# A change to a kernel

A Trainium2 kernel in raw Bass. Each change is traced through the code before it is run; then its result is given, and at the end why.

## The inputs

From the reference program:

~~~python
D_MODEL = 1024
BATCH = 1
SEQ = 512
DEPTH = 1
CHUNK = 64
Q_BLOCK = 128
NORM_EPS = 1e-6
MASK_VALUE = -1e30
TINY = 1e-30
MIX_WIDTH = D_MODEL
HGRN_HEADS = 4
HGRN_WIDTH = MIX_WIDTH // 4
HGRN_KEY_DIM = HGRN_WIDTH // HGRN_HEADS
HGRN_VAL_DIM = HGRN_WIDTH // HGRN_HEADS
POOL_WINDOWS = (2, 4, 8, 16)
POOL_GROUPS = len(POOL_WINDOWS)
POOL_WIDTH = MIX_WIDTH // 4
POOL_GROUP_DIM = POOL_WIDTH // POOL_GROUPS
FOX_HEADS = 8
FOX_WIDTH = MIX_WIDTH // 2
FOX_HEAD_DIM = FOX_WIDTH // FOX_HEADS
IN_WIDTHS = (HGRN_WIDTH, HGRN_WIDTH, HGRN_WIDTH, HGRN_WIDTH,
             POOL_WIDTH, POOL_WIDTH,
             FOX_WIDTH, FOX_WIDTH, FOX_WIDTH, FOX_WIDTH, FOX_HEADS)
IN_WIDTH = int(sum(IN_WIDTHS))
IN_SPLIT_POINTS = tuple(int(v) for v in np.cumsum(IN_WIDTHS)[:-1])
RWKV_HEAD = 64
RWKV_HEADS = D_MODEL // RWKV_HEAD
RWKV_DIM = RWKV_HEADS * RWKV_HEAD
DECAY_LORA = 64
ICLR_LORA = 64
GATE_LORA = 160
GN_EPS = 64e-5
RWKV_COLS = sum(RWKV_SPLIT)
NSA_HEAD = 64
CONV_W = 3
def setup_inputs(seed=0):
    out = dict(first_inputs(seed))
    for name, value in second_inputs(seed + 1).items():
        if name != "x":
            out[name + "_2"] = value
    return out
def setup_inputs(seed=0):
    import zlib
    import numpy as np
    out = dict(_drawn_inputs(seed))
    spreads = {}
    factors = {'rwkv_a0_2': 2.791, 'rwkv_ln_b_2': 4.801, 'cmp_pos_k_2': 8.0, 'ffn_conv_b_2': 4.124}
    for name, (base, spread) in spreads.items():
        noise = np.random.default_rng([zlib.crc32(name.encode()), seed]).standard_normal(out[name].shape)
        drawn = base * np.exp(spread * noise) if base else spread * noise
        out[name] = __import__('jax').numpy.asarray(drawn.astype(out[name].dtype))
    for name, factor in factors.items():
        out[name] = (out[name] * factor).astype(out[name].dtype)
    return out
~~~

## The kernel

This version passes the check below. Parts that the changes do not touch are left out, as marked.

~~~python
import concourse.bass as bass
from concourse import mybir
from contextlib import ExitStack
FP32 = mybir.dt.float32
FP32R = mybir.dt.float32r
ALU = mybir.AluOpType
ACT = mybir.ActivationFunctionType
AX = mybir.AxisListType
P = 128
T = 512
TT = T // P
D = 1024
# ... lines 13 to 56 left out
def build_program(nc, d, x_saved, fc_saved, out):
    with ExitStack() as ctx:
# ... lines 59 to 154 left out
        lo_wa, lo_g1, lo_g2 = view(at, T), view(at + 512, T), view(at + 1024, T)
        at += 1536
        lora_w, g2_a, g2_b = view(at, D), view(at + 1024, D), view(at + 2048, D)
# ... lines 158 to 178 left out
        both = (slice(0, DH), slice(DH, P))
# ... lines 180 to 198 left out
        g_q, t3_q = (b_h.rearrange("p n t -> p (n t)"), k_h.rearrange("p n t -> p (n t)"))
        g_q, t3_q = (x.rearrange("p (c x) -> p c x", c=TT) for x in (g_q, t3_q))
# ... lines 201 to 297 left out
            jobs(("p1", name), TT if name in ("i", "v") else 1)
            if name in LEVEL_AFTER:
                jobs(("hl", LEVEL_AFTER[name]), 4 if LEVELS[LEVEL_AFTER[name]] == 64 else 2)
            if name in STATE_AFTER:
                jobs(("hs", STATE_AFTER[name]), 1)
            if name == "i":
                jobs("hk", 2)
        first_of_all_banks = total[0]
        attention_jobs("fox", FOX_HEADS * TT // 4, True)
        jobs("y1", 8)
        jobs("n2", KT)
        jobs("lora", 3)
        J = {}
        def job(*key):
            J[key] = total[0]
            total[0] += 1
        def twice(q, *kinds):
            for kind in kinds:
                for n in range(2):
                    job(q, kind, n)
        for q in range(4):
            if q == 0:
                job(q, "k", 0)
            twice(q, "decay", "a")
            job(q, "k", 1)
            job(q, "r", 0)
            job(q, "ss")
            job(q, "r", 1)
            twice(q, "kk")
            job(q, "v", 0)
            if q:
                twice(q - 1, "out")
            job(q, "v", 1)
            twice(q, "tb", "tk", "low")
            for c in range(TT):
                for x in range(2):
                    job(q, "gram", c, x)
            twice(q, "tv")
            job(q, "bonus")
            for lev, kinds in enumerate((("pa", "pb"), ("pa", "pb", "pd"), ("pa", "pd"))):
                for g in range(2):
                    for kind in kinds:
                        job(q, kind, g, lev)
            for g in range(2):
                job(q, "pd", g, 3)
                job(q, "x0", g)
            for g in range(2):
                job(q, "mx", g)
                job(q, "mu", g, 0)
            twice(q, "ta")
            for g in range(2):
                job(q, "my", g, 0)
# ... lines 350 to 356 stand in the diff
                job(q, "w", c)
# ... lines 358 to 364 stand in the diff
            job(q, "st")
        jobs("kcvc", 4)
        twice(3, "out")
        for n in range(8):
            job("q", n)
            for key in ((), ("hidden", 0), ("hidden", 1), ("blocks", 0), ("blocks", 1), ("gates", 0), ("gates", 1), ())[n:n + 1]:
                if key:
                    job(*key)
        job("cs", 0)
        def block_jobs(i):
            for m in range(3):
                job("cv", i, m)
            if i < TT - 1:
                job("cs", i + 1)
        jobs("ks", 2)
        block_jobs(0)
        jobs("vs", 4)
        block_jobs(1)
        jobs("kw", 2)
        block_jobs(2)
        jobs("vw", 4)
        block_jobs(3)
        attention_jobs("nsa", NSA_HEADS * TT // 2)
        jobs("merge", 32)
        jobs("y2", 8)
        jobs("n3", KT)
        jobs("ff", 44)
        jobs("y3", 8)
        def ra(q, kind, n=0):
            return J[q, kind, n]
        full = [sem(f"bank_full{b}") for b in range(BANKS)]
        free = [sem(f"bank_free{b}") for b in range(BANKS)]
        def bank_use(j):
            if j < first_of_all_banks:
                return j % FEW_BANKS, j // FEW_BANKS
            b, n = (j - first_of_all_banks) % BANKS, (j - first_of_all_banks) // BANKS
            return b, n + ((first_of_all_banks - b + FEW_BANKS - 1) // FEW_BANKS if b < FEW_BANKS else 0)
        def ps(j):
            return bank[bank_use(j)[0]][:, :]
        def wait_full(eng, j):
            b, n = bank_use(j)
            eng.wait_ge(full[b], n + 1)
        def wait_read(eng, j):
            b, n = bank_use(j)
            eng.wait_ge(free[b], n + 1)
        def claim(pe, j):
            b, n = bank_use(j)
            if n:
                pe.wait_ge(free[b], n)
            elif b >= FEW_BANKS:
                pe.wait_ge(sem("hg_taken"), b - FEW_BANKS + 1)
        def cols(w, a, b):
# ... lines 417 to 423 left out
        def add_use(loads, k, width, cuts, releases):
# ... lines 425 to 428 left out
            for (ks, cs), (how, value) in zip(cuts, releases):
# ... lines 430 to 434 left out
                if how == "job":
                    piece_of[value] = p
                    use_of[value] = n
        def channels(job, *loads, apart=1):
            width = sum(src.shape[2] for _, src in loads)
            cuts = [(slice(0, KT), slice(a, min(a + P, width))) for a in range(0, width, P)]
            add_use(loads, KT, width, cuts, [("job", job + apart * n) for n in range(len(cuts))])
        def tokens(job, w, a, width, rows=D, by_tile=False):
# ... lines 443 to 445 left out
            while k < rows // P:
                nk = min(2 * per_piece, rows // P - k)
                src = w[k * P:(k + nk) * P, a:a + width].rearrange("(k p) c -> p k c", p=P)
                cuts = [(slice(x, x + per_piece), slice(0, width)) for x in range(0, nk, per_piece)]
                ends = []
                for n in range(len(cuts)):
                    if k + (n + 1) * per_piece + held >= rows // P:
                        ends.append(("job", job + TT - 1))
# ... lines 454 to 458 left out
            for i in range(TT - 1):
                piece_of[job + i] = piece_of[job + TT - 1]
# ... lines 461 to 513 left out
        def wait_released(eng, p):
            how, value = released[p]
            if how == "job":
# ... lines 517 to 538 left out
        L_RW = plan_loads("rwkv", [(lora_w, d["c_lora_w"]), (g2_a, d["rwkv_g2_2"][0:128, :]),
                                   (g2_b[96:128], d["rwkv_g2_2"][128:160, :]),
# ... lines 541 to 562 left out
        def fox_quad(k):
            i, units = tile_of(k), []
            for tile in (2 * (k // TT), 2 * (k // TT) + 1):
                for x in range(2):
                    half, h = slice(x * DH, x * DH + DH), 2 * tile + x
# ... lines 568 to 570 left out
        def nsa_quad(k):
            p, i, units = k // TT, tile_of(k), []
            for keys, v in ((k_s, v_s), (k_w, v_w)):
                for x in range(2):
                    half, g = slice(x * DH, x * DH + DH), 2 * (p // 4) + x
# ... lines 576 to 597 left out
        def _(sp):
# ... lines 599 to 631 left out
            for i in range(TT):
                for hf in range(2) if i == TT - 1 else (None,):
                    part = slice(0, D) if hf is None else slice(512 * hf, 512 * hf + 512)
# ... lines 635 to 638 left out
        def _(pe):
            def mm(o, w, x, first=True, last=True):
                return pe.matmul(o, w, x, start=first, stop=last)
            def fill(j, ins):
                ins.then_inc(full[bank_use(j)[0]], 1)
            def transposes(j, tiles, width=P):
                claim(pe, j)
                for i, t in enumerate(tiles):
                    ins = pe.transpose(ps(j)[:, i * P:(i + 1) * P], t, ident)
                fill(j, ins)
            def mm3(o, w, x, first, last):
                mm(o, w[0], x[0], first, False)
                mm(o, w[0], x[1], False, False)
                return mm(o, w[1], x[0], False, last)
# ... lines 653 to 658 left out
            def to_channels(j, x, turned=None):
                w = take_piece()
                claim(pe, j)
# ... lines 662 to 666 left out
                fill(j, ins)
            def to_tokens(j0, x, width, ready=None, by_tile=False):
                k0, kt = 0, x[0].shape[1]
                while k0 < kt:
# ... lines 671 to 678 left out
                    for i, m in order:
                        if k0 == 0:
                            claim(pe, j0 + i)
# ... lines 682 to 686 left out
                        if k0 + nk * (m + 1) == kt:
                            fill(j0 + i, ins)
# ... lines 689 to 691 left out
            def norm(n, xn):
                first = FEW_BANKS if n == 0 else KT
                for ks in (range(first), range(first, KT)):
                    for i in range(TT):
                        pe.wait_ge(sem("norm_scaled"), TT * n + i + 1)
                        for k in ks:
                            j = base["n%d" % (n + 1)] + k
                            if i == 0:
                                claim(pe, j)
                            ins = pe.transpose(ps(j)[:, i * P:(i + 1) * P], xn[:, i, k * P:(k + 1) * P], ident)
                            if i == TT - 1:
                                fill(j, ins)
            def attend(name, between=()):
                order = base[name]
                done, quads, quad, probs, pt = ATT[name]
                def scores(s, b):
# ... lines 708 to 710 left out
                    for x in range(2):
                        if b == 0 or not shared(s):
                            claim(pe, order["S", s, 2 * b + x])
                    for x in range(2):
                        q, keys, _ = quad(s)[2 * b + x]
                        j = order["S", s, 2 * b + x]
                        ins = mm(ps(j)[:, at_:at_ + w], q, keys, True, name == "nsa")
                        if last and name == "nsa":
                            fill(j, ins)
                    if name == "fox":
                        for x in range(2):
                            j = order["S", s, 2 * b + x]
                            ins = mm(ps(j)[:, at_ + w - P:at_ + w], ident_r, mask_r, False, True)
                            if last:
                                fill(j, ins)
# ... lines 726 to 730 left out
                for s in range(quads + 3):
# ... lines 732 to 737 left out
                    if s >= 3:
# ... lines 739 to 743 left out
                        claim(pe, j)
                        units = quad(k)
                        for b in range(2):
                            for n in range(tile_of(k) + 1):
                                for x in range(2):
                                    ins = mm(ps(j)[x * DH:x * DH + DH, b * P:(b + 1) * P], units[2 * b + x][2][n],
                                             pt[:, (4 * k + 2 * b + x) % 8, n * P:(n + 1) * P], n == 0, n == tile_of(k))
                        pe.wait_ge(sem("factors_ready"), done + k + 1)
                        for b in range(2):
                            for x in range(2):
                                ins = mm(ps(j)[x * DH:x * DH + DH, 256 + b * P:256 + (b + 1) * P],
                                         across(factors(k)[:, 2 * b + x:2 * b + x + 1]), ident)
                        fill(j, ins)
# ... lines 757 to 764 left out
            def level_products(i):
# ... lines 766 to 771 left out
                if LEVELS[i] != 64:
                    j = base["hl", i]
                    for x in range(2):
                        claim(pe, j + x)
                    for c in range(TT):
                        for n in range(2):
                            at_ = (2 * c + n) * DH
                            for x in range(2):
                                half = slice(x * DH, x * DH + DH)
                                for z in range(2):
                                    tok = slice(c * P + z * DH, c * P + z * DH + DH)
                                    ins = mm(ps(j + x)[z * DH:z * DH + DH, at_:at_ + DH], k[half, n, tok], q[half, n, tok])
                                if c == TT - 1 and n == 1:
                                    fill(j + x, ins)
                    return
                for pair in range(2):
                    j = base["hl", i] + 2 * pair
                    for x in range(2):
                        claim(pe, j + x)
                    for m in range(4):
                        c, n = 2 * pair + m // 2, m % 2
                        for x in range(2):
                            half = slice(x * DH, x * DH + DH)
                            tok = slice(c * P, (c + 1) * P)
                            ins = mm(ps(j + x)[:, m * P:(m + 1) * P], k[half, n, tok], q[half, n, tok])
                            if m == 3:
                                fill(j + x, ins)
            for name in P1:
# ... lines 800 to 810 left out
                if name in STATE_AFTER:
# ... lines 812 to 817 left out
                    claim(pe, j)
                    for n in range(2):
                        ch = slice(n * P, (n + 1) * P)
                        ins = mm(ps(j)[:, ch], hk_keys[:, n, c, :], hv_tok[:, c, ch])
                    fill(j, ins)
# ... lines 823 to 826 left out
            for n in range(2):
                for c in range(TT):
                    tok = slice(c * P, (c + 1) * P)
                    if c:
                        mm(bank[6 + n][:, tok], hg_state[:, c - 1, n, :], hg_q[:, n, tok], True, False)
                    for x in range(2):
                        ins = mm(bank[6 + n][x * DH:x * DH + DH, tok],
# ... lines 834 to 836 left out
            def by_head(j, src):
                claim(pe, j)
                for c in range(TT):
                    for n in range(2):
                        ins = mm(ps(j)[:, 4 * c + 2 * n:4 * c + 2 * n + 2], src[:, n, c * P:(c + 1) * P], head_sel)
                fill(j, ins)
            def spread(j, scale, n):
                claim(pe, j)
                for c in range(TT):
                    for x in range(2):
                        at_ = 4 * c + 2 * n + x
                        ins = mm(ps(j)[x * DH:x * DH + DH, c * P:(c + 1) * P], across(scale[:, at_:at_ + 1]), ident)
                fill(j, ins)
            def hg_squares():
# ... lines 851 to 853 left out
                for c in range(2):
                    j = fox["pool", c]
                    claim(pe, j)
                    fill(j, mm(ps(j), pool_w[:, c, :], pool_s[:, c, 16:528]))
            def hg_spread():
                pe.wait_ge(sem("hg_scale"), 1)
                for n in range(2):
                    spread(fox["spread", n], hg_stat, n)
            for name in P1:
                if name[0:2] in ("qc", "kc"):
                    wait_read(pe, base["p1", name])
            for i in range(TT):
                wait_read(pe, base["p1", "v"] + i)
            pe.wait_ge(sem("mask_ready"), 1)
            attend("fox", (hg_squares, hg_spread))
            project_out("y1", (mix_hi, mix_lo), "mix_lo")
            norm(1, norm_2)
            for n in range(3):
                to_channels(base["lora"] + n, h_both, None if n else "n2")
            to_channels(J[0, "k", 0], h_both)
            have(pe, "rwkv")
            pe.wait_ge(sem("lora_ready"), 1)
            heads = [(n, x, 2 * n + x, both[x]) for n in range(2) for x in range(2)]
            def plain(t):
                return lambda z, c, h: t[both[z], c, h, :]
            def b_gram(z, c, h):
                return gram_a(z)[both[z], c, h, :]
            def pair_of_tiles(j, g, w, x):
                left, right = (t if t is b_gram else plain(t) for t in (w, x))
                claim(pe, j)
                for c in (2 * g, 2 * g + 1):
                    for h in range(4):
                        at_ = (4 * (c % 2) + h) * DH
                        for z in range(2):
                            ins = mm(ps(j)[both[z], at_:at_ + DH], left(z, c, h), right(z, c, h))
                fill(j, ins)
            def values_of_keys(j, g):
                claim(pe, j)
                for c in (2 * g, 2 * g + 1):
                    for h in range(4):
                        at_ = (4 * (c % 2) + h) * DH
                        for z in range(2):
                            other = both[1 - z]
                            ins = mm(ps(j)[both[z], at_:at_ + DH], gram_a(z)[other, c, h, :], uv[other, z, c, h * DH:(h + 1) * DH])
                fill(j, ins)
            def turned(j, g, w):
                claim(pe, j)
                for c in (2 * g, 2 * g + 1):
                    for h in range(4):
                        at_ = (4 * (c % 2) + h) * DH
                        for z in both:
                            ins = mm(ps(j)[z, at_:at_ + DH], w[z, c, h, :], ident[z, z])
                fill(j, ins)
            def rwkv_out(q):
# ... lines 908 to 913 stand in the diff
                return ins
            for q in range(4):
                for kind, half in (("decay", slice(0, 64)), ("a", slice(64, 128))):
                    for n in range(2):
                        j = J[q, kind, n]
                        c0 = (2 * q + n) * P
                        claim(pe, j)
                        fill(j, mm(ps(j), lora_w[half, c0:c0 + P], lo_wa[half, :]))
                to_channels(J[q, "k", 1], h_both)
                to_channels(J[q, "r", 0], h_both)
                pe.wait_ge(sem("kk_squares"), 2 * (q + 1))
                by_head(J[q, "ss"], t1_q)
                to_channels(J[q, "r", 1], h_both)
                w_v = take_piece()
                claim(pe, J[q, "v", 0])
                some_channels(J[q, "v", 0], w_v, range(3))
                pe.wait_ge(sem("kk_scale"), q + 1)
                for n in range(2):
                    spread(J[q, "kk", n], kk_stat, n)
                fill(J[q, "v", 0], some_channels(J[q, "v", 0], w_v, range(3, KT)))
                if q:
                    rwkv_out(q - 1)
                to_channels(J[q, "v", 1], h_both)
                pe.wait_ge(sem("operands_ready"), 2 * q + 1)
                for kind, src in (("tb", b_h), ("tk", k_h)):
                    for n in range(2):
                        transposes(J[q, kind, n], [src[:, n, i * P:(i + 1) * P] for i in range(TT)])
                pe.wait_ge(sem("operands_ready"), 2 * (q + 1))
                for x in range(2):
                    claim(pe, J[q, "low", x])
                for c in range(TT):
                    for n in range(2):
                        at_ = (2 * c + n) * DH
                        for x in range(2):
                            for z in both:
                                tok = slice(c * P + z.start, c * P + z.stop)
                                ins = mm(ps(J[q, "low", x])[z, at_:at_ + DH], a_r[both[x], n, c, 0, z], b_h[both[x], n, tok])
                            if c == TT - 1 and n == 1:
                                fill(J[q, "low", x], ins)
                for c in range(TT):
                    for x in range(2):
                        claim(pe, J[q, "gram", c, x])
                    for n in range(2):
                        for m, src in enumerate((b_h, k_h)):
                            for x in range(2):
                                j = J[q, "gram", c, x]
                                for z in range(2):
                                    at_ = 256 * n + P * z
                                    tok = slice(c * P + z * DH, c * P + z * DH + DH)
                                    ins = mm(ps(j)[both[z ^ m], at_:at_ + P], src[both[x], n, tok], a_r[both[x], n, c, :, both[z]])
                                if n == 1 and m == 1:
                                    fill(j, ins)
                pe.wait_ge(sem("mixed"), 3 + 6 * (q + 1))
                for n in range(2):
                    transposes(J[q, "tv", n], [v_q[:, n, c * P:(c + 1) * P] for c in range(TT)])
                by_head(J[q, "bonus"], t1_q)
                for g in range(2):
                    pe.wait_ge(sem("powers_started"), 2 * q + g + 1)
                    for c in (2 * g, 2 * g + 1):
                        for x in range(2):
                            wait_read(pe, J[q, "gram", c, x])
                    pair_of_tiles(J[q, "pa", g, 0], g, b_gram, pw_even)
                    pair_of_tiles(J[q, "pb", g, 0], g, pw_even, b_gram)
                for g in range(2):
                    wait_read(pe, J[q, "pa", g, 0])
                    wait_read(pe, J[q, "pb", g, 0])
                    pair_of_tiles(J[q, "pa", g, 1], g, pwt, pw_odd)
                    pair_of_tiles(J[q, "pb", g, 1], g, pw_odd, pwt)
                    pe.wait_ge(sem("inv_started"), 2 * q + g + 1)
                    pair_of_tiles(J[q, "pd", g, 1], g, pw_odd, invt)
                for g in range(2):
                    wait_read(pe, J[q, "pa", g, 1])
                    wait_read(pe, J[q, "pb", g, 1])
                    pair_of_tiles(J[q, "pa", g, 2], g, pwt, pw_even)
                    wait_read(pe, J[q, "pd", g, 1])
                    pair_of_tiles(J[q, "pd", g, 2], g, pw_even, invt)
                pe.wait_ge(sem("v_centred"), q + 1)
                for g in range(2):
                    wait_read(pe, J[q, "pa", g, 2])
                    wait_read(pe, J[q, "pd", g, 2])
                    pair_of_tiles(J[q, "pd", g, 3], g, pw_odd, invt)
                    values_of_keys(J[q, "x0", g], g)
                for g in range(2):
                    wait_read(pe, J[q, "pd", g, 3])
                    turned(J[q, "mx", g], g, invt)
                    pe.wait_ge(sem("between_ready"), 4 * q + g + 1)
                    pair_of_tiles(J[q, "mu", g, 0], g, e_m[0], invt)
                for n in range(2):
                    transposes(J[q, "ta", n], [a_r[:, n, c, 0, :] for c in range(TT)])
                for g in range(2):
                    wait_read(pe, J[q, "mx", g])
                    wait_read(pe, J[q, "mu", g, 0])
                    pair_of_tiles(J[q, "my", g, 0], g, inv, mid)
                    pair_of_tiles(J[q, "mz", g], g, mid, inv)
                for g in range(2):
# ... lines 1009 to 1021 stand in the diff
                    pair_of_tiles(J[q, "my", g, 1], g, inv, mid)
                for n in range(2):
                    wait_read(pe, J[q, "ta", n])
                for c in range(TT):
                    if c % 2 == 0:
                        wait_read(pe, J[q, "my", c // 2, 1])
                        wait_read(pe, J[q, "x0", c // 2])
                    j = J[q, "w", c]
                    claim(pe, j)
                    for h in range(4):
                        for z in both:
                            ins = mm(ps(j)[z, h * P:(h + 1) * P], invt[z, c, h, :], x_a[z, c, h, :])
                    fill(j, ins)
                for kind in ("tb", "tk"):
                    for n in range(2):
                        wait_read(pe, J[q, kind, n])
                for g in range(2):
                    for z in range(2):
                        claim(pe, J[q, "e", g, z])
                    for c in (2 * g, 2 * g + 1):
                        wait_read(pe, J[q, "w", c])
                        for n in range(2):
                            at_ = 256 * n + P * (c % 2)
                            for z in range(2):
                                j = J[q, "e", g, z]
                                for x in range(2):
                                    h = 2 * n + x
                                    ins = mm(ps(j)[both[x], at_:at_ + P], w_k[both[z], c, h, :], keys_and_reads(z, c, h))
                                if c == 2 * g + 1 and n == 1:
                                    fill(j, ins)
                for z in range(2):
                    claim(pe, J[q, "s", z])
                for c in range(TT):
                    for n in range(2):
                        at_ = P * 2 * n + DH * c
                        for z in range(2):
                            j = J[q, "s", z]
                            for x in range(2):
                                ch = slice((2 * n + x) * DH, (2 * n + x + 1) * DH)
                                ins = mm(ps(j)[both[x], at_:at_ + DH], bk_tok[:, z, c, ch], uv[:, z, c, ch])
                            if c == TT - 1 and n == 1:
                                fill(j, ins)
                if q < 3:
                    w_next = take_piece()
                    claim(pe, J[q + 1, "k", 0])
                o = {}
                for x in range(2):
                    claim(pe, J[q, "y", x])
                    for c in range(TT):
                        for n in range(2):
                            o[c, n, x] = ps(J[q, "y", x])[:, (2 * c + n) * DH:(2 * c + n + 1) * DH]
                for c in range(TT):
                    for n, x, h, _ in heads:
                        for z in range(2):
                            ins = mm(o[c, n, x][both[z]], gram_r(z)[:, c, h, :], uv[:, z, c, h * DH:(h + 1) * DH], c == 0 and n == 0,
                                     False)
                ins.then_inc(sem("y_started"), 1)
                st = J[q, "st"]
                claim(pe, st)
                if q < 3:
                    some_channels(J[q + 1, "k", 0], w_next, (0,))
                for z in range(2):
                    wait_read(pe, J[q, "s", z])
                def state_before(m):
                    return s_part[:, 0, :, 0, :] if m == 1 else s_all[:, m - 2]
                def y_of_states(ms):
                    for n in range(2):
                        for x in range(2):
                            for m in ms:
                                c, z = m // 2, m % 2
                                ins = mm(o[c, n, x][both[z]], a_r[both[x], n, c, 1, both[z]], state_before(m)[both[x], n, :],
                                         False, m >= 6 and n == 1)
                            if ms[-1] == 7 and n == 1:
                                fill(J[q, "y", x], ins)
                for m in range(1, 8):
                    c, z = m // 2, m % 2
                    wait_read(pe, J[q, "e", c // 2, z])
                    if m == 7:
                        wait_read(pe, st)
                    elif m > 1:
                        pe.wait_ge(sem("state_ready"), 5 * q + m - 1)
                    if m < 7:
                        for n in range(2):
                            for x in both:
                                ins = mm(ps(st)[x, n * DH:(n + 1) * DH], m_all[x, z, n, c, :], state_before(m)[x, n, :])
                        if m < 6:
                            ins.then_inc(sem("state_full"), 1)
                        else:
                            fill(st, ins)
                    if m == 1:
                        pe.wait_ge(sem("y_started"), q + 1)
                    if m in (3, 5, 7):
                        y_of_states((1, 2, 3) if m == 3 else (m - 1, m))
                    if q < 3 and m < 7:
                        some_channels(J[q + 1, "k", 0], w_next, (m,))
                if q < 3:
                    fill(J[q + 1, "k", 0], some_channels(J[q + 1, "k", 0], w_next, (7,)))
            for n in range(4):
                to_channels(base["kcvc"] + n, h_both)
            rwkv_out(3)
            def hidden(m):
# ... lines 1123 to 1127 left out
                claim(pe, j)
                for t in range(16):
                    ins = mm(ps(j)[:, 0:5 * CMP_N], w1[:, t, :], x[:, :, t % 8, t // 8:t // 8 + CMP_N], t == 0, t == 15)
                fill(j, ins)
            def block_keys():
                j = J["blocks", 0]
                pe.wait_ge(sem("hidden_ready"), 1)
                claim(pe, j)
                fill(j, mm(ps(j)[0:64, 0:128], w2k, hid_k.rearrange("p g n -> p (g n)")))
            def block_tokens():
                j = J["blocks", 1]
                pe.wait_ge(sem("hidden_ready"), 2)
                claim(pe, j)
                for y in range(2):
                    ins = mm(ps(j)[:, y * DH:(y + 1) * DH], hid2[:, y, :], w2v)
                fill(j, ins)
            def gate_channels():
                j = J["gates", 0]
                pe.wait_ge(sem("gate_lo"), 1)
                claim(pe, j)
# ... lines 1148 to 1150 left out
                fill(j, ins)
            def gate_tokens():
                j = J["gates", 1]
                wait_read(pe, J["gates", 0])
                claim(pe, j)
                for i in range(TT):
                    ins = mm(ps(j)[:, 48 * i:48 * i + 48], gates_raw[0:48, i * P:(i + 1) * P], ident[0:48, 0:48])
                fill(j, ins)
# ... lines 1159 to 1169 left out
            def block_scores(i):
                j = J["cs", i]
                claim(pe, j)
                for p in range(8):
                    ins = mm(ps(j)[:, p * DH:(p + 1) * DH], q_n[:, p, i * P:(i + 1) * P], k_bd[:, p // 4, :])
                fill(j, ins)
            def block_values(i):
# ... lines 1177 to 1179 left out
                for m in range(2):
                    claim(pe, J["cv", i, 1 + m])
                for b in range(4):
                    for m, half in enumerate(both):
                        ins = mm(ps(J["cv", i, 1 + m])[:, b * P:(b + 1) * P], v_bd[half, b // 2, :],
                                 c_pt[half, i % 2, b * P:(b + 1) * P])
                        if b == 3:
                            fill(J["cv", i, 1 + m], ins)
# ... lines 1188 to 1220 left out
        def _(act):
# ... lines 1222 to 1231 left out
            def copy_out(j, o, scale=1.0, width=512, parts=slice(0, P)):
                wait_full(act, j)
                read(j, run(o, ps(j)[parts, 0:width], ACT.Copy, scale=scale))
# ... lines 1235 to 1308 left out
            for name in P1:
# ... lines 1310 to 1325 left out
                elif kind == "i":
                    for i in range(TT):
                        copy_out(j + i, hv_tok[:, i, :], width=256)
                elif kind == "u":
                    copy_out(j, u_b[:, n, :])
                elif kind == "qc":
                    copy_out(j, q_c[:, n, :], scale=-DH ** -0.5)
                elif kind == "kc":
                    copy_out(j, k_c[:, n, :])
# ... lines 1335 to 1337 left out
                else:
                    for i in range(TT):
                        copy_out(j + i, v_c[:, i, :])
# ... lines 1341 to 1356 left out
                elif name == "i":
                    for n in range(2):
                        copy_out(base["hk"] + n, hk_tok[:, n, :])
# ... lines 1360 to 1425 left out
            run(lo_g1, lo_g1, ACT.Sigmoid)
            run(lo_g2, lo_g2, ACT.Sigmoid).then_inc(sem("lora_ready"), 1)
# ... lines 1428 to 1430 left out
            def to_pair(j, g, o):
                copy_out(j, o[:, 2 * g:2 * g + 2].rearrange("p c h x -> p (c h x)"))
            def rwkv_out(q):
                for n in range(2):
                    copy_out(J[q, "out", n], oa_t[:, 2 * q + n, :])
# ... lines 1436 to 1447 left out
            for q in range(4):
# ... lines 1449 to 1452 left out
                        read(j, run(dst[:, n, :], ps(j), ACT.Sigmoid, bias=params(bias, 2 * q + n)))
                act.wait_ge(sem("mixed"), 3 + 6 * q + 1)
                run(t1_q[:, 0, :], k_q[:, 0, :], ACT.Square, scale=params("k_k", 2 * q)).then_inc(sem("kk_squares"), 1)
                mix_of(q, "k", 1)
                stream_to(J[q, "r", 0])
                act.wait_ge(sem("mixed"), 3 + 6 * q + 2)
                run(t1_q[:, 1, :], k_q[:, 1, :], ACT.Square, scale=params("k_k", 2 * q + 1)).then_inc(sem("kk_squares"), 1)
                act.wait_ge(sem("decay_sums"), q + 1)
                run(pi_q, b_q, ACT.Exp, bias=stat[:, 33:34], scale=-LOG_DECAY)
                run(pp_q, pp_q, ACT.Exp, bias=stat[:, 32:33], scale=LOG_DECAY)
                run(last_p, b_q.rearrange("p n (c t) -> p (n c) t", t=CHUNK)[:, :, CHUNK - 1], ACT.Exp, scale=LOG_DECAY)
                run(pm_q, b_q, ACT.Exp, bias=stat[:, 32:33], scale=LOG_DECAY).then_inc(sem("decays_ready"), 1)
                mix_of(q, "r", 0)
                stream_to(J[q, "r", 1])
                if q:
                    root("gn", q - 1, stat[:, 56:72], stat[:, 56:72])
                wait_read(act, J[q, "ss"])
                run(kk_stat, kk_stat, ACT.Sqrt).then_inc(sem("kk_root"), 1)
                mix_of(q, "r", 1)
                mix_of(q, "v", 0)
                stream_to(J[q, "v", 1])
                if q:
                    rwkv_out(q - 1)
                mix_of(q, "v", 1)
                if q:
                    act.wait_ge(sem("gates_ready"), q)
                for m, kind in enumerate(("tb", "tk", "tv")):
                    for n in range(2):
                        j, ch = J[q, kind, n], slice(n * P, (n + 1) * P)
                        wait_full(act, j)
                        src = ps(j).rearrange("p (c x) -> p c x", c=TT)
                        if kind == "tv":
                            ins = run(v_tok[:, :, ch], src, ACT.Copy)
                        else:
                            for z in range(2):
                                ins = run(bk_tok[both[z ^ m], z, :, ch], src[both[z]], ACT.Copy)
                        read(j, ins)
                for lev in range(3):
                    for g in range(2):
                        to_pair(J[q, "pa", g, lev], g, pw_even if lev == 1 else pw_odd)
                    if lev == 0:
                        stream_to(ra(q + 1, "k") if q < 3 else base["kcvc"])
                for g in range(2):
                    to_heads(J[q, "x0", g], x_a[:, 2 * g:2 * g + 2, :, 0:DH].rearrange("p c h v -> p (c h) v"))
                for g in range(2):
                    to_pair(J[q, "mx", g], g, inv)
                    to_pair(J[q, "mu", g, 0], g, mid)
                for n in range(2):
                    j = J[q, "ta", n]
                    wait_full(act, j)
                    read(j, run(x_a[:, :, 2 * n:2 * n + 2, DH:P],
                                ps(j).rearrange("p (c x k) -> p c x k", c=TT, x=2), ACT.Copy))
# ... lines 1505 to 1511 stand in the diff
                    src = ps(j).rearrange("p (h x) -> p h x", h=4)
                    run(w_k[:, c], src[:, :, DH:P], ACT.Copy)
# ... lines 1514 to 1519 stand in the diff
                    stream_to(J[q + 1, "k", 1])
                for x in range(2):
                    wait_read(act, J[q, "y", x])
                run(sq_q, y_q, ACT.Square).then_inc(sem("gn_squared"), 1)
            act.wait_ge(sem("gates_ready"), 4)
            root("gn", 3, stat[:, 56:72], stat[:, 56:72])
            for m, dst in enumerate((xk, xv)):
                for n in range(2):
                    j = base["kcvc"] + 2 * m + n
                    stream_to(j)
                    wait_full(act, j)
                    halves_ = (slice(0, DH), slice(DH, P))
                    for x, src in enumerate(halves_):
                        by_block = ps(j)[src, :].rearrange("p (m t y) -> p y t m", t=8, y=2)
                        for y, half in enumerate(halves_):
                            ins = run(dst[half, 2 * n + x], by_block[:, y], ACT.Copy)
                    read(j, ins)
            rwkv_out(3)
            def gelu(m):
                act.wait_ge(sem("gelu_arg"), m + 1)
                run(hs, h2, ACT.Sigmoid, scale=1.5957691216057308).then_inc(sem("gelu_sig"), 1)
            for n in range(8):
                if n in (2, 3):
                    gelu(n - 2)
                stream_to(J["q", n])
                if n == 3:
                    have(act, "nsa")
                    hi_of("gate", gl_hi, gl_w)
                copy_out(J["q", n], q_n[:, n, :], scale=-DH ** -0.5)
                if n == 3:
                    j = J["blocks", 0]
                    wait_full(act, j)
                    act.wait_ge(sem("keys_zero"), 1)
                    for g in range(4):
                        x = g % 2
                        ins = run(k_bd[x * DH:x * DH + DH, g // 2, x * 32:x * 32 + 32], ps(j)[0:64, g * 32:(g + 1) * 32],
                                  ACT.Copy, scale=-1.0)
                    read(j, ins)
                if n == 5:
                    wait_full(act, J["gates", 0])
                    read(J["gates", 0], run(gates_raw[0:48, :], ps(J["gates", 0])[0:48, :], ACT.Copy))
            j = J["gates", 1]
            wait_full(act, j)
            read(j, run(gates.rearrange("p i b h -> p i b h"), ps(j)[:, 0:192].rearrange("p (i h b) -> p i b h", i=TT, h=16),
                        ACT.Sigmoid))
            def keys_out(name, k):
                for m in range(2):
                    j = base[name] + m
                    stream_to(j)
                    copy_out(j, k[:, m, :])
            def block_exp(i):
                act.wait_ge(sem("cmp_shifted"), i + 1)
                run(c_sc[:, i % 2, :], c_sc[:, i % 2, :], ACT.Exp).then_inc(sem("cmp_exp"), 1)
            def block_out(i):
                if i >= 2:
                    wait_full(act, J["cv", i - 2, 2])
                copy_out(J["cv", i, 0], c_pt[:, i % 2, :])
# ... lines 1577 to 1580 left out
            def values_out(name, v):
                stream_to(base[name])
                for i in range(TT):
                    copy_out(base[name] + i, v[:, i, :], width=256)
# ... lines 1585 to 1632 left out
            for n in range(11):
                for m in range(4):
# ... lines 1635 to 1638 left out
                    copy_out(base["ff"] + u, ff_pad[:, u % 4, 2:514])
# ... lines 1640 to 1657 left out
        def _(pool):
# ... lines 1659 to 1672 left out
            for c in range(2):
                a, b = pool_pad[:, c], pool_s[:, c]
                after(pool.tensor_tensor(b[:, 16:528], a[:, 16:528], a[:, 15:527], ALU.add))
                if c == 0:
                    up = slice(64, 128)
# ... lines 1678 to 1687 left out
            pool.memset(g2_b[0:96, :], 0.0)
            have(pool, "rwkv")
            def scale_output(q):
                pool.wait_ge(sem("gates_ready"), q + 1)
                pool.wait_ge(sem("y_scaled"), q + 1)
                after(pool.tensor_tensor(y_q, y_q, g_q, ALU.mult))
                pool.tensor_tensor(y_q, y_q, t3_q, ALU.add).then_inc(sem("rwkv_o_ready"), 1)
            for q in range(4):
# ... lines 1696 to 1704 left out
                for g in range(2):
# ... lines 1706 to 1708 left out
                    two = slice(2 * g, 2 * g + 2)
# ... lines 1710 to 1731 left out
                after(pool.tensor_tensor(t3_q, t3_q, g_q, ALU.mult))
                pool.tensor_tensor(g_q, g_q, over(ln_q[:, 0, :], TT), ALU.mult).then_inc(sem("gates_ready"), 1)
            scale_output(3)
        @block.vector
        def _(dve):
# ... lines 1737 to 1781 left out
            def residual(name, n, y, gain, done, xn=None):
                def with_gain(j, i, part):
                    return tt(y[:, i, part], ps(j), gain[:, part], ALU.mult)
                lo, hi = slice(0, 512), slice(512, D)
# ... lines 1786 to 1792 left out
                for i in range(TT + 1):
                    if i < TT:
# ... lines 1795 to 1800 left out
                        for part in (lo, hi) if xn is None and i == TT - 1 else (slice(0, D),):
# ... lines 1802 to 1863 left out
            def level_take(i):
# ... lines 1865 to 1877 left out
                for x in range(2):
# ... lines 1879 to 1883 left out
                    for z in range(2):
                        part = slice(z * DH, z * DH + DH)
# ... lines 1886 to 1968 left out
            def fox_finish(k, j):
                tiles, tok = slice(2 * (k // TT), 2 * (k // TT) + 2), slice(tile_of(k) * P, (tile_of(k) + 1) * P)
                o = mix_t[:, 4 + 2 * (k // TT):6 + 2 * (k // TT), tok]
                two = ps(j).rearrange("p (m b t) -> p m b t", m=2, b=2)
                m = mark(tt(o, two[:, 0], silu_gc[:, tiles, tok], ALU.mult))
# ... lines 1974 to 2024 left out
            for n, o in enumerate((lo_wa, lo_g1, lo_g2)):
# ... lines 2026 to 2046 left out
            for q in range(4):
# ... lines 2048 to 2157 left out
                for g in range(2):
                    two = slice(2 * g, 2 * g + 2)
# ... lines 2160 to 2358 left out
def _constants():
# ... lines 2360 to 2388 left out
    tok = (np.arange(TT)[None, :, None] * P + np.arange(P)[:, None, None]).astype(f)
    seen = (16 * n + 31 <= tok) & (n < CMP_N)
    slopes = 2.0 ** (-8.0 * np.arange(1, 17) / 16)
    bias = -slopes.astype(f)[None, None, :, None] * (tok - (16 * n + 15.5).astype(f))[:, :, None, :]
# ... lines 2393 to 2398 left out
def _layouts(a):
# ... lines 2400 to 2423 left out
    for g in range(4):
        s = slice((g % 2) * DH, (g % 2) * DH + DH)
# ... lines 2426 to 2456 left out
~~~

## The check

Each version is built for the chip and then run in the instruction-level simulator with its race detector on. The run must end, and the outputs must be finite and agree with the reference within bounds. A version can fail by a data race, a semaphore race, a deadlock, NaN or inf, wrong values, a read of memory that it has not written, or a refusal by the build. The simulator fills memory that was never written with NaN and refuses most reads of bytes that still belong to an earlier tile.

## Change 1, to the kernel above

~~~diff
--- before.py
+++ after.py
@@ -350,7 +350,6 @@
                 job(q, "mz", g)
             for g in range(2):
                 job(q, "mu", g, 1)
-                job(q, "g", g)
             for g in range(2):
                 job(q, "my", g, 1)
             for c in range(TT):
@@ -358,7 +357,9 @@
             for g in range(2):
                 for z in range(2):
                     job(q, "e", g, z)
+            job(q, "g", 0)
             twice(q, "s")
+            job(q, "g", 1)
             if q < 3:
                 job(q + 1, "k", 0)
             twice(q, "y")
@@ -908,6 +909,14 @@
                 pe.wait_ge(sem("rwkv_o_ready"), q + 1)
                 for n in range(2):
                     transposes(J[q, "out", n], [y_q[:, c, n * P:(n + 1) * P] for c in range(TT)])
+            def gates_part(q, g):
+                j = J[q, "g", g]
+                claim(pe, j)
+                for c in range(2):
+                    tok = slice((2 * g + c) * P, (2 * g + c + 1) * P)
+                    mm(ps(j)[:, c * 256:(c + 1) * 256], lo_g1[:, tok], g2_a[:, 256 * q:256 * q + 256], True, False)
+                    ins = mm(ps(j)[:, c * 256:(c + 1) * 256], lo_g2[:, tok], g2_b[:, 256 * q:256 * q + 256], False, True)
+                fill(j, ins)
             def some_channels(j, w, ks):
                 for k in ks:
                     ins = mm3(ps(j), [v[:, k, :] for v in w], [v[:, k, :] for v in h_both], k == 0, k == KT - 1)
@@ -1009,13 +1018,6 @@
                     wait_read(pe, J[q, "my", g, 0])
                     pe.wait_ge(sem("between_ready"), 4 * q + g + 3)
                     pair_of_tiles(J[q, "mu", g, 1], g, e_m[1], invt)
-                    j = J[q, "g", g]
-                    claim(pe, j)
-                    for c in range(2):
-                        tok = slice((2 * g + c) * P, (2 * g + c + 1) * P)
-                        mm(ps(j)[:, c * 256:(c + 1) * 256], lo_g1[:, tok], g2_a[:, 256 * q:256 * q + 256], True, False)
-                        ins = mm(ps(j)[:, c * 256:(c + 1) * 256], lo_g2[:, tok], g2_b[:, 256 * q:256 * q + 256], False, True)
-                    fill(j, ins)
                 for g in range(2):
                     wait_read(pe, J[q, "mu", g, 1])
                     wait_read(pe, J[q, "mz", g])
@@ -1505,7 +1507,6 @@
                 phase_loads(act, "ln", L_LN[q])
                 for g in range(2):
                     to_pair(J[q, "mu", g, 1], g, mid)
-                    copy_out(J[q, "g", g], g_q[:, 2 * g:2 * g + 2, :].rearrange("p c x -> p (c x)"))
                 for c in (0, 2):
                     j = J[q, "w", c]
                     wait_full(act, j)
@@ -1514,6 +1515,8 @@
                     for z in range(2):
                         ins = run(uv[both[z], z, c].rearrange("p (h v) -> p h v", h=4), src[both[z], :, 0:DH], ACT.Copy)
                     read(j, ins)
+                for g in range(2):
+                    copy_out(J[q, "g", g], g_q[:, 2 * g:2 * g + 2, :].rearrange("p c x -> p (c x)"))
                 y_out(q)
                 if q < 3:
                     mix_of(q + 1, "k", 0)
~~~

### Trace

1. The hunks, in order.
   - 350: removes `job(q, "g", g)` from the `mu` level 1 loop, so every later job number of that q moves down by two.
   - 358: adds `job(q, "g", 0)` before `twice(q, "s")` and `job(q, "g", 1)` after it. This changes which PSUM bank g, s, the next q's k 0, y and st use.
   - 908: adds the PE helper `gates_part(q, g)`. It claims the bank, does four matmuls from `lo_g1`, `lo_g2`, `g2_a`, `g2_b`, then `fill(j, ins)`.
   - 1009: removes the same seven lines from the PE loop over g that issues `mu` level 1.
   - 1505: removes ACT's `copy_out(J[q, "g", g], g_q...)` after `to_pair(J[q, "mu", g, 1], g, mid)`.
   - 1514: adds the same copy on ACT in its own loop, after the loop over `c in (0, 2)` and before `y_out(q)`.

2. Job numbers. Let E be the number of `e` (0,0) for a q below 3. Before E stand the four `w` jobs, E-4 to E-1. After the change:
   - e: E to E+3
   - g 0: E+4
   - s: E+5 and E+6
   - g 1: E+7
   - next q's k 0: E+8
   - y: E+9 and E+10
   - st: E+11
   - next q's `decay` 0: E+12

   The total per q is unchanged: two jobs removed, two added. `J` is keyed by name, so readers and writers still agree on the number. `jobs` that follow the rwkv part keep their numbers.

3. Banks. PSUM has 8 banks, and the Trainium skill's PSUM page gives the same count. The line that sets `BANKS` is left out. If it is 8, a job j takes the bank of j-8 in this part, by `(j - first_of_all_banks) % BANKS`. Then g 0 follows w 0, s 0 follows w 1, s 1 follows w 2, g 1 follows w 3, k 0 follows e (0,0), y 0 and y 1 follow e (0,1) and e (1,0), and st follows e (1,1). The next `decay` 0 follows g 0. `claim` waits on `free[b]` at n for each, so reuse is guarded wherever the claim is issued. The count and the wait come from the same `bank_use`.

4. The semaphore counts of one bank. `fill` increments `full[b]` once per job. `wait_full` asks for n + 1, and `claim` asks `free[b]` for n. The scheme holds only if every numbered job is filled once and read once. Question: does each g job still get its fill?

5. The helper's body is in order as text. For g = 0 it covers tokens 0 to 255 in two chunks of 128, each writing 256 columns: 512 fp32, one full bank. `start` is True on the first matmul of each half and False on the second. The second half's start clears the has_written bits of the whole bank, but the first half's pair is already finished by then, and clearing bits does not clear data. The operands are the ones the removed block used. Nothing is wrong inside the body.

6. Where is it called? The PE stream of q after the change is traced through the printed lines.
   - The `mu` level 1 loop has `wait_read` of `my` level 0, the wait on `between_ready`, `pair_of_tiles(J[q, "mu", g, 1], g, e_m[1], invt)`, and nothing else.
   - The next loop does `mz` waits and `my` level 1.
   - Then come the `ta` waits, the w jobs, the `tb` and `tk` waits, and the e jobs.
   - Then `claim(pe, J[q, "s", z])` and the s matmuls, ending `fill(j, ins)`.
   - Directly after these comes `if q < 3:` with `w_next = take_piece()`.
   - Then the y and state parts and the next q.

   All of this is printed, and no line in it says `gates_part(q, 0)` or `gates_part(q, 1)`.

7. Could a call stand in a left-out line? The left-out lines are the same in both versions, and the name `gates_part` did not exist before. The hunk headers confirm that no further lines were inserted. Line offsets are -1 after the first hunk, +1 after the second, +9 after the third (908 to 909 is +1, plus eight lines) and +2 after the fourth, which removes seven. The fifth hunk's header is `-1505 +1507`, which is +2, and after it removes one line the sixth is `-1514 +1515`. Nothing was added between 1021 and 1505, the region where a call would have to be. The helper is therefore defined and never run.

8. Effect at q = 0 on ACT. ACT reads the `mu` level 1 results, then w 0 and w 2 as before. It then issues `copy_out(J[0, "g", 0], ...)`, whose first line is `wait_full(act, j)`. Let b be the bank of J[0,"g",0] and n its use number. The uses 0 to n-1 of b were filled, so `full[b]` is at n, and the wait asks for n + 1.

9. Can a later fill of b meet that wait by accident? The next job on b under 8 banks is J[1,"decay",0]. On PE it starts with `claim(pe, j)`, which waits for `free[b]` to reach n + 1. The read of g 0 would give that increment, and ACT only reaches that read after the wait of step 8. PE issues in order, so neither the matmul nor its increment can come first. With another value of `BANKS` the next job on b is a different one, but its claim has the same form. For q = 0 the closed circle is:
   - ACT waits for `full[b]` at n + 1.
   - PE's only remaining source of it waits for `free[b]` at n + 1.
   - ACT holds that.

10. How far do the engines get? PE never claims or fills g, so it passes on to the s jobs, whose claims need w 1 and w 2 read. ACT reads w 0 and w 2 before the g copies. The reader of w 1 and w 3 is in left-out lines. PE may stop earlier than the claim of `decay`: `y_out(q)` stands after the g copies on ACT, and `mix_of(q + 1, "k", 0)` too. Either way ACT does not move again, and `gn_squared` for q = 0, which is incremented after `wait_read(act, J[q, "y", x])`, never comes.

11. Other suspicion: do the shifted banks make a second circle? st now shares its bank with e (1,1), and `claim(pe, st)` precedes the state loop. Whether e (1,1) is read before the states exist depends on left-out vector lines, so it stays open. It would also be a wait that never ends, not another kind of fault.

12. Other suspicion: does moving the copy of g later race on `g_q`? `g_q` is a view over `b_h`, which PE reads for the `tb`, low and gram jobs. A later write only moves it further from those reads. Its consumer after the copy, Pool's `t3_q, g_q` multiply, has its waits in left-out lines. The copy itself is never reached, so no access there can conflict.

13. Weighing. The missing fill of J[q,"g",g] is certain on every schedule and is met at q = 0. No wrong value can reach an output, because ACT stops at the first g copy. No new operand offends a hardware rule, since the new helper emits no instruction. The forecast is that ACT waits for ever on the full semaphore of g 0's bank and PE cannot get past the next claim of that bank: a deadlock.

Verdict before the run: it deadlocks (chance of passing: 2 in 100).

### Result

The version deadlocked.

~~~text
DeadlockException: Deadlock detected!
simulate(): machine quiescent with 27 timeline(s) still parked — deadlock:
  Core 0: ACT waits for PE, PE waits for ACT.
  Core 0: ACT is stuck at I-12412 (Activation, kernel.py:1231): ban
~~~

## Trying a fix

Steps 6 to 9 found it: `gates_part` has no call, so ACT's stop at I-12412 fits the wait on the g bank; the message is cut after "ban". A repair must supply both calls, at the places the job order gives: before the s claims and after the s fills.

~~~diff
--- before.py
+++ after.py
@@ -1052,4 +1052,5 @@
                                 if c == 2 * g + 1 and n == 1:
                                     fill(j, ins)
+                gates_part(q, 0)
                 for z in range(2):
                     claim(pe, J[q, "s", z])
@@ -1064,4 +1065,5 @@
                             if c == TT - 1 and n == 1:
                                 fill(j, ins)
+                gates_part(q, 1)
                 if q < 3:
                     w_next = take_piece()
~~~

Each g job now gets one claim and one fill, in job order, and ACT's copy supplies the matching read. If `BANKS` is 8, g 0 and g 1 claim the banks of w 0 and w 3, whose reads PE has already awaited in the e loop. The remaining risk is the shifted banks: `claim(pe, st)` needs e (1,1) read before the states advance, and that reader is left out. This seems likely to hold. Chance of passing: 88 in 100.

The patched version passed the check.

The patched version passed, so the two calls supply the missing fills and the patch cures the fault. It gives up no printed part of change 1: the g job order and the later copy into `g_q` stay. The forecast's `BANKS` of 8 and its reader of e (1,1) rest on left-out lines; the run met no deadlock there but does not show those lines. The patched version was not run on a chip.

## Why change 1 failed

By the code's rule, a reader that waits with `wait_full` can pass only after its job's `fill`: `wait_full` asks for n + 1, and in the printed lines only `fill` increments `full[b]`. Before the change, the PE loop for `mu` level 1 claimed and filled each g job itself, and ACT copied it right after the same `mu` job. A chip would hang too (not run), since the Trainium skill's "Debugging Trainium Hangs" lists an unsatisfiable semaphore wait as a cause.

The trace in hindsight. The forecast was right. Steps 6 and 7 decided it: no call in the printed PE stream, and hunk offsets that leave no room for one. Two statements in step 1 are false. The first is "every later job number of that q moves down by two". Only the jobs from `my` level 1 through `e` move by two; `mu` level 1 of g = 1 and both s jobs move by one, and the next k 0, y and st keep their numbers. The second is that the added jobs change which bank "the next q's k 0, y and st use": with the same numbers these keep their banks, and of the jobs named there only g and s change bank. Step 2's table is correct. Step 3 assumed 8 banks because the `BANKS` line is left out; steps 10 to 12 also rested partly on left-out lines. The patched version has the same job order and the same late `g_q` copy, so the simulator found no fault in the doubts of steps 11 and 12.

To carry over. When a block that fills a numbered PSUM job is moved into a helper, find the helper's calls in the PE stream and match each remaining full wait to the fill of its own job. Within one bank the fills must come in job order.
